# A change to a kernel

A Trainium2 kernel in raw Bass. Each change is traced through the code before it is run; then its result is given, and at the end why.

## The inputs

From the reference program:

~~~python
D_MODEL = 1024
BATCH = 1
SEQ = 256
DEPTH = 2
CHUNK = 64
MEM_LEN = 256
Q_BLOCK = 128
N_MIXERS = 2
DA_HEADS = 6
DA_HEAD_DIM = 64
DA_WIDTH = DA_HEADS * 2 * DA_HEAD_DIM
HG_HEADS = 6
HG_KEY_DIM = 128
HG_VAL_DIM = 128
HG_KEY_WIDTH = HG_HEADS * HG_KEY_DIM
HG_VAL_WIDTH = HG_HEADS * HG_VAL_DIM
MEM_HEADS = 4
MEM_HEAD_DIM = 64
MEM_WIDTH = MEM_HEADS * MEM_HEAD_DIM
MIX_WIDTH = DA_WIDTH + MEM_WIDTH
D_FF_DENSE = 2816
N_EXPERTS = 8
TOP_K = 2
D_FF_EXPERT = 3584
EPS = 1e-6
MASK_VALUE = -1e30
N_A = (DEPTH + 1) // 2
N_B = DEPTH // 2
F32 = jnp.float32
RET_HEADS = 4
RET_DK = 256
RET_DV = 512
RET_CHUNK = 128
MLA_HEADS = 8
MLA_NOPE = 128
MLA_ROPE = 64
MLA_V = 128
MLA_Q_RANK = 256
MLA_KV_RANK = 256
ATTN_Q_BLOCK = 128
MOBA_HEADS = 16
MOBA_DH = D_MODEL // MOBA_HEADS
MOBA_BLOCK = 256
MOBA_TOPK = 3
MOBA_Q_CHUNK = 32
ROPE_THETA = 10000.0
LN_EPS = 1e-5
RMS_EPS = 1e-6
NEG = -1e30
DN_ALPHA = (2.0 * DEPTH) ** 0.25
DN_BETA = (8.0 * DEPTH) ** -0.25
N_ODD = DEPTH // 2
def setup_inputs(seed=0):
    out = dict(first_inputs(seed))
    for name, value in second_inputs(seed + 1).items():
        if name != "x":
            out[name + "_2"] = value
    for name, value in third_inputs(seed + 2).items():
        if name != "x":
            out[name + "_3"] = value
    return out
def setup_inputs(seed=0):
    import zlib
    import numpy as np
    out = dict(_drawn_inputs(seed))
    spreads = {}
    factors = {'a_mem_norm': 8.0,
     'b_out_norm': 3.324,
     'b_mem_norm': 8.0,
     'q_norm_even_2': 8.0,
     'kv_norm_even_2': 8.0,
     'norm_post_3': 2.958,
     'mlstm_conv_b_3': 2.692}
    for name, (base, spread) in spreads.items():
        noise = np.random.default_rng([zlib.crc32(name.encode()), seed]).standard_normal(out[name].shape)
        drawn = base * np.exp(spread * noise) if base else spread * noise
        out[name] = __import__('jax').numpy.asarray(drawn.astype(out[name].dtype))
    for name, factor in factors.items():
        out[name] = (out[name] * factor).astype(out[name].dtype)
    return out
~~~

## The kernel

This version passes the check below. Parts that the changes do not touch are left out, as marked.

~~~python
from contextlib import ExitStack, contextmanager
import numpy as np
import concourse.bass as bass
from concourse import mybir
F32 = mybir.dt.float32
F32R = mybir.dt.float32r
I32 = mybir.dt.int32
U32 = mybir.dt.uint32
ACT = mybir.ActivationFunctionType
ALU = mybir.AluOpType
AX_X = mybir.AxisListType.X
ds = bass.ds
P = 128
S = 256
TT = S // P
D = 1024
DC = D // P
SLOTS = 3
SLOT = 4096
STAGE_SEMS = (range(148, 190), range(190, 232))
NEG = -1e30
def alibi_slopes(n):
    return 2.0 ** (-8.0 * np.arange(1, n + 1) / n)
def constant_arrays():
# ... lines 25 to 31 left out
    causal = np.where(t[None, :] <= t[:, None], 0.0, NEG)
# ... lines 33 to 43 left out
    for half in (64, 32, 16, 8, 4, 2, 1):
# ... lines 45 to 55 left out
    half = np.zeros((P, P))
# ... lines 57 to 64 left out
    c["freq"] = np.stack([np.repeat(ret[:64], 2), np.repeat(ret[64:], 2), np.tile(ang, 4)], 1)
# ... lines 66 to 68 left out
    c["experts"] = np.tile(np.arange(8.0), (P, 1))
# ... lines 70 to 98 left out
        self.eng, self.sem, self.n = eng, sem, 0
# ... lines 100 to 106 left out
    def sem(self, name):
        s = self.stack.enter_context(self.nc.semaphore(name, num=self.sems[self.n]))
        self.n += 1
        return s
# ... lines 111 to 127 left out
    half = nk // 2
# ... lines 129 to 139 left out
    r.acc, r.n, r.tiles, r.rows, r.loads, r.bias = acc, n, tiles, rows, loads or whole, bias
# ... lines 141 to 154 left out
def grouped_loads(w, nk, outer, inner, pick):
    def loads(p):
# ... lines 157 to 165 left out
class Stream:
# ... lines 167 to 194 left out
        m.slot = (r.first + j) % SLOTS
# ... lines 196 to 198 left out
        m.bank, m.before = group % SLOTS, i + group // SLOTS
        m.halves = i * (per * r.parts) + (r.halves + j * r.parts)
# ... lines 201 to 204 left out
    def load(self, sp, r, i, j):
        m = self.place(r, i, j)
        if nonzero(m.uses):
            sp.wait_ge(self.k.panel_used, m.number - (SLOTS - 1))
        for dst, src in (r.loads(m.p) if r.kind != "experts" else r.expert_loads(i + j // r.per_turn, j % r.per_turn)):
            sp.dma_start(dst(self.k.ring[:, m.slot, :]), src).then_inc(self.k.panel_loaded[m.slot], 16)
    def load_range(self, sp, a, b):
        while a < b:
            r, p = self.flat[a]
            n = min(r.count - p, b - a)
            trips = n // r.per_turn if n >= 2 * r.per_turn and a >= SLOTS else 0
            if trips:
                with sp.Fori(0, trips) as i:
                    for j in range(r.per_turn):
                        self.load(sp, r, i, p + j)
            for m in range(trips * r.per_turn, n):
                self.load(sp, r, 0, p + m)
            a += n
    def ahead(self, sp):
        i = self.at
        nxt = self.starts[i + 1] if i + 1 < len(self.starts) else len(self.flat)
        end = min(nxt + SLOTS, len(self.flat))
# ... lines 227 to 229 left out
        self.load_range(sp, self.starts[i] + SLOTS, end)
    def round_weights(self, act, m, halves=(0, 1)):
        k = self.k
        for h in halves[0:m.r.parts]:
            if h == 0:
                act.wait_ge(k.panel_loaded[m.slot], m.landed)
# ... lines 236 to 238 left out
            elif h == 0:
                if nonzero(m.panels_before):
                    act.wait_ge(k.panel_used, m.panels_before)
            elif nonzero(m.number):
                act.wait_ge(k.panel_used, m.number)
            b = (m.buffer + h) % 2
            src = m.r.part_view(k.ring[:, m.slot, :], m.j, h)
            k.nc.scalar.activation(self.part(k.w_hi, b, m), src, ACT.Copy).then_inc(k.hi_ready, 1)
    def rest_of_weights(self, dve, m, halves=(0, 1)):
        k = self.k
        for h in halves[0:m.r.parts]:
            dve.wait_ge(k.hi_ready, m.halves + (h + 1))
            b = (m.buffer + h) % 2
            src = m.r.part_view(k.ring[:, m.slot, :], m.j, h)
# ... lines 253 to 257 left out
    def each(self, eng, r, body):
        trips = r.count // SLOTS if r.count >= 2 * SLOTS and r.acc == 1 and r.group >= SLOTS and r.parts == 2 else 0
        if trips:
            with eng.Fori(0, trips) as i:
                for j in range(SLOTS):
                    body(self.place(r, i, j))
        for p in range(trips * SLOTS, r.count):
# ... lines 265 to 273 left out
    def each_with_next(self, eng, runs, prepare, body, side, evict_first=False):
        for step in side.get(0, ()):
            step()
        self.open_stage(prepare)
        for step in side.get(1, ()):
            step()
        for n, r in enumerate(runs):
            trips = (r.count - 1) // SLOTS if r.count > 2 * SLOTS and r.acc == 1 and r.group >= SLOTS and r.parts == 2 else 0
            if side:
                trips = 0
            if trips:
                with eng.Fori(0, trips) as i:
                    for j in range(SLOTS):
                        prepare(self.place(r, i, j + 1))
                        body(self.place(r, i, j))
            for p in range(trips * SLOTS, r.count):
                if p + 1 < r.count:
                    prepare(self.place(r, 0, p + 1))
                elif n + 1 < len(runs):
                    prepare(self.place(runs[n + 1], 0, 0))
                elif not evict_first:
# ... lines 295 to 298 left out
                for step in side.get(r.first - runs[0].first + p + 2, ()):
                    step()
    def products(self, pe, m, by_chunk=False):
        k, nc, r = self.k, self.k.nc, m.r
        begins, ends = m.j % r.acc == 0, m.j % r.acc == r.acc - 1
        if not r.split:
            pe.wait_ge(k.panel_loaded[m.slot], m.landed)
# ... lines 306 to 309 left out
        for h in range(max(r.parts, 1)):
# ... lines 311 to 315 left out
            else:
                rounds = ((None, ((k.ring[:, m.slot, 0:nk * width].rearrange("p (k c) -> p k c", k=nk), src),)),)
            for o in range(width // P if kind == "F" else r.tiles):
                if r.kind == "R":
                    out = k.ps[:, 2 * m.bank, 0:S]
                elif kind == "F":
                    at = (h * (width // P) + o) * (r.n if r.acc == 1 else 512)
                    out = k.ps[:, 2 * m.bank + at // 512, at % 512:at % 512 + r.n]
                elif r.kind == "FT":
# ... lines 325 to 332 left out
                for n, c in ((n, c) for n in range(len(rounds)) for c in range(nk)):
# ... lines 334 to 341 left out
                    for i, (w, x) in enumerate(passes):
                        if r.kind == "R":
                            lhs, rhs = (k.w_hi, k.w_lo)[n][:, b, c * width:c * width + P], x[:, c, :]
                        elif kind == "F":
# ... lines 346 to 352 left out
                if r.bias is not None and closes and kind == "T":
                    row = r.bias(m.p) if r.kind == "FT" else r.bias(m.p)[:, at:at + width]
# ... lines 355 to 358 left out
    def stage(self, name, side=None, extra=(), source=(), features=None, norm=False, heads=None,
              first_turns=0, last_turns=0, spare="six"):
# ... lines 361 to 367 left out
        with stage(k, name) as st:
            extra_loaded = st.sem("extra_loaded") if extra else None
            steps = side(st) if side else {}
            if features:
                first = self.place(runs[0], 0, 0).bank
                banks = [2 * ((first + 1 + i // 2) % SLOTS) + i % 2 for i in range(4)]
                turn, high, low, self.features_split = features_of(k, st, banks, *features)
                for c in range(DC):
                    steps.setdefault("act", {}).setdefault(0, []).append(lambda c=c: high(c))
                    steps.setdefault("dve", {}).setdefault(0, []).append(lambda c=c: low(c))
# ... lines 378 to 381 left out
            if source:
                source_high = st.sem("source_high")
                self.source_split = st.sem("source_split")
                for q in range(len(source)):
                    steps.setdefault("act", {}).setdefault(q, []).append(lambda q=q: high_parts(q))
                    steps.setdefault("dve", {}).setdefault(q, []).append(lambda q=q: low_parts(q))
# ... lines 388 to 394 left out
            def low_parts(q):
                values, high, low = source[q]
                for i, at in quads(q):
                    if at.start < values.shape[1]:
                        nc.vector.wait_ge(source_high, 2 * q + i + 1)
                        nc.vector.tensor_tensor(low[:, at, :], values[:, at, :], high[:, at, :].bitcast(F32),
# ... lines 401 to 406 stand in the diff
                if extra:
                    sp.wait_ge(extra_loaded, 16 * len(extra))
                for step in steps.get("sp", ()):
                    step()
            @st.block.tensor
            def _(pe):
                beside = steps.get("pe")
                turn_identity(k, first_turns, 7)
                for step in (beside or {}).get(0, ()):
                    step()
                if features:
                    for c in range(DC):
                        turn(c)
                for r in runs:
                    if not beside and not features:
                        self.each(pe, r, lambda m: self.products(pe, m))
                        continue
                    for p in range(r.count):
                        self.products(pe, self.place(r, 0, p), by_chunk=features and r is runs[0] and p == 0)
                        if not beside:
                            continue
                        for step in beside.get(r.first - runs[0].first + p + 2, ()):
                            step()
                if last_turns and spare == "six":
                    turn_identity(k, last_turns, 6)
                elif last_turns and spare == "unused":
                    used = [self.place(runs[-1], 0, i).bank for i in range(2)]
                    turn_identity(k, last_turns, 2 * next(b for b in range(SLOTS) if b not in used))
                elif last_turns:
                    panels = [(r, p) for r in runs for p in range(r.count)]
                    m = self.place(panels[-3][0], 0, panels[-3][1])
                    pe.wait_ge(k.group_read[m.bank], m.before + 1)
                    turn_identity(k, last_turns, 2 * m.bank)
            @st.block.scalar
            def _(act):
                self.each_with_next(act, runs, lambda m, halves=(0, 1): self.round_weights(act, m, halves),
                                    lambda m: evict(act, m, "act"), steps.get("act", {}))
            @st.block.vector
            def _(dve):
                self.each_with_next(dve, runs, lambda m, halves=(0, 1): self.rest_of_weights(dve, m, halves),
                                    lambda m: evict(dve, m, "dve"), steps.get("dve", {}), evict_first=norm)
            if "pool" in steps:
                @st.block.gpsimd
                def _(pool):
                    for step in steps["pool"]:
                        step()
        self.at += 1
def turn_identity(k, n, bank):
    for _ in range(n):
        k.nc.tensor.transpose(k.ps[:, bank, 0:P], k.ident[:, :], k.ident[:, :])
def to_features(dst, c0=0, func=ACT.Copy, chunks=4, bias=None, scale=1.0):
    def evict(nc, banks, p):
        flat = banks.rearrange("p b n -> p (b n)")
        if bias is None:
            return nc.scalar.activation(dst[:, ds(p * 4 + c0, chunks), :].rearrange("p c n -> p (c n)"),
                                        flat[:, 0:chunks * dst.shape[2]], func, scale=scale)
        n = dst.shape[2]
        for c in range(chunks):
            last = nc.scalar.activation(dst[:, ds(p * 4 + (c0 + c), 1), :].rearrange("p c n -> p (c n)"),
# ... lines 466 to 468 left out
def to_tokens(dst, f0=0, width=512):
    def evict(nc, banks, p):
        return nc.scalar.activation(dst[:, :, ds(p * 512 + f0, width)], banks[:, :, 0:width], ACT.Copy)
# ... lines 472 to 477 left out
def half_features(dst, func=ACT.Copy, bias=None, scale=1.0):
    def evict(nc, bank):
        if bias is None:
            return nc.scalar.activation(dst.rearrange("p c n -> p (c n)"), bank, func, scale=scale)
        for c in range(2):
            last = nc.scalar.activation(dst[:, c, :], bank[:, c * S:(c + 1) * S], func, bias=bias(c))
        return last
    return evict
def half_tokens(dst):
    def evict(nc, bank):
        return nc.scalar.activation(dst, bank.rearrange("p (t n) -> p t n", t=TT), ACT.Copy)
# ... lines 489 to 498 left out
def features_of(k, st, banks, x, out, gain=None, shift=None):
    nc = k.nc
    turned, high_ready, split = st.sem("turned"), st.sem("high_ready"), st.sem("features_split")
# ... lines 502 to 508 left out
    def turn(c):
# ... lines 510 to 515 left out
        last.then_inc(turned, 1)
    def high(c):
        if shifts_first(c):
            if c % 2:
                return
            nc.scalar.wait_ge(turned, pair(c))
# ... lines 522 to 527 left out
        nc.scalar.wait_ge(turned, pair(c))
# ... lines 529 to 549 left out
def layer_scales(k, st, halves, w_gain, w_bias, moments=True):
# ... lines 551 to 580 left out
    def roots():
# ... lines 582 to 584 left out
    return {"act": {0: [request], last_: [roots]},
            "dve": {first: [lambda: half_sums(0)], last_: [lambda: half_sums(1), normalise]}}, normed
def layer_then_rms_scales(k, st, halves, w_gain, w_bias):
    nc = k.nc
    steps, normed = layer_scales(k, st, halves, w_gain, w_bias)
    squares_summed, rms_ready, rms_scale = st.sem("squares_summed"), st.sem("rms_ready"), st.sem("rms_scale")
    run_ = k.stream.jobs[k.stream.at][0]
    bank = k.stream.place(run_, 0, halves[1]).bank
    free = [b for b in range(2 * SLOTS + 2) if b // 2 != bank][0:2 * TT]
# ... lines 594 to 617 left out
def scales_of(k, st, eps=1e-6):
# ... lines 619 to 628 left out
    def first_half():
        nc.vector.wait_ge(squares_summed, 1)
        nc.vector.tensor_scalar(k.stat[:, 4:6], k.stat[:, 0:2], 1.0 / D, eps, ALU.mult, ALU.add).then_inc(half_ready, 1)
    def roots():
# ... lines 633 to 638 left out
    def scales():
# ... lines 640 to 644 left out
    return squares, first_half, roots, scales
def residual_scales(k, st):
    squares, first_half, roots, scales = scales_of(k, st)
# ... lines 648 to 651 left out
        k.nc.scalar.wait_ge(k.group_read[m.bank], m.before + 1)
        squares(half, k.x, junk)
    return {"act": {2: [lambda: added(0)], 3: [lambda: added(1), roots]}, "dve": {2: [first_half], 3: [scales]}}
def input_scales(k, st):
# ... lines 656 to 666 stand in the diff
    return evict
def router_steps(k, st, v, x, gain_row):
    nc = k.nc
    rows_turned = st.sem("rows_turned")
    steps = scaled_tokens(k, st, x, gain_row)
# ... lines 672 to 688 left out
def normed_features(k, name, x, out, gain=None, shift=None, eps=1e-6, second=None, zeros=None):
    nc = k.nc
    with stage(k, name) as st:
# ... lines 692 to 707 left out
        def _(act):
# ... lines 709 to 715 left out
            for c in range(DC):
# ... lines 717 to 727 left out
        def _(dve):
# ... lines 729 to 740 left out
            for c in range(DC):
# ... lines 742 to 748 left out
                elif shift is None:
# ... lines 750 to 754 left out
        def _(pe):
            if gain is not None:
                pe.wait_ge(scaled, TT)
            for c in range(DC):
# ... lines 759 to 763 left out
def feature_norm(k, name, x, heads, per, out, tmp, eps, pieces, center=False, gain=None, one_gain=None, shift=None,
                 gate=None):
    nc = k.nc
    with stage(k, name) as st:
# ... lines 768 to 828 left out
        def _(dve):
            o = Order(dve, dve_order)
            def finish(p):
# ... lines 832 to 835 left out
                dst = of(out, p) if plain else of(x, p)
                if one_gain is None:
                    last = nc.vector.tensor_tensor(dst, of(x, p), spread(root(p), p), ALU.mult)
                else:
                    assert per == 1
                    h = h1 - h0
                    last = nc.vector.scalar_tensor_tensor(dst.rearrange("p h g n -> p (h g) n"),
# ... lines 843 to 872 left out
def head_steps(k, st, parts, gain, tmp, gate=None):
# ... lines 874 to 956 left out
    u.causal = causal
# ... lines 958 to 962 left out
def attention(k, name, groups, work, last_turns=0, scaled=True):
    nc = k.nc
    units = []
    for g, (us, r0, dv, dst, gate) in enumerate(groups):
# ... lines 967 to 973 left out
    with stage(k, name) as st:
# ... lines 975 to 980 left out
        def _(pe):
            for s in range(n_units + 3):
# ... lines 983 to 991 left out
                if 2 <= s <= n_units + 1:
# ... lines 993 to 999 left out
                    for b, rows, first_token, to in u.blocks:
                        for t, at, n in sorted(u.tiles):
                            if t * P < first_token:
                                continue
                            turned = k.ps[0:rows, 2 + m % 2, to + t * P - first_token:to + (t + 1) * P - first_token]
# ... lines 1005 to 1025 left out
        def _(dve):
# ... lines 1027 to 1079 left out
            def outputs(m):
                u, g, _, is_last = units[m]
                if is_last and groups[g][4] is not None:
                    _, r0, dv, dst, gate = groups[g]
# ... lines 1084 to 1094 left out
        def _(act):
            for s in range(n_units + 4):
# ... lines 1097 to 1117 left out
                if s >= 4:
                    m = s - 4
                    u, g, _, is_last = units[m]
                    if is_last and groups[g][4] is None:
                        _, r0, dv, dst, _ = groups[g]
                        act.wait_ge(values_done, m + 1)
                        nc.scalar.activation(dst, k.ps[r0:r0 + dv, 4 + g % 2, 0:S], ACT.Copy).then_inc(out_read, 1)
# ... lines 1125 to 1137 left out
        f0, half = (c - gu) * 4, rows(c) // 2
# ... lines 1139 to 1149 left out
    r.gu, r.tiles, r.experts, r.rows = gu, tiles, experts, rows
    return r
def modulation_sums(k, st, w, v):
    nc = k.nc
    loaded = [nc.alloc_semaphore(f"ada_loaded{i}") for i in range(3)]
# ... lines 1155 to 1178 left out
def swiglu(k, name, x, h_in, hidden, gated, raw, weight=None, extra=(), beside=None, features=None):
    nc, stream = k.nc, k.stream
# ... lines 1181 to 1199 left out
    with stage(k, name) as st:
# ... lines 1201 to 1205 left out
        squares, first_half, roots, scales = scales_of(k, st)
        x_added = st.sem("x_added")
        @st.block.sync
        def _(sp):
            for dst, src in extra:
                sp.dma_start(dst, src).then_inc(extra_loaded, 16)
            stream.ahead(sp)
            if extra:
                sp.wait_ge(extra_loaded, 16 * len(extra))
# ... lines 1215 to 1318 left out
TURNED_ROOM = S * 2 // (TURNED_RANK + 1)
REST = TURNED_ROOM - P
# ... lines 1321 to 1341 left out
def plan_routed(k, v):
# ... lines 1343 to 1360 left out
    half = lambda pair_: tuple(x.rearrange("p c (s n) -> p (c s) n", s=2)[:, 0:DC, :] for x in pair_)
    picked_one = (one_tile("picked_one_hi", 14336, 8), one_tile("picked_one_lo", 15360, 8))
    v.picked = {1: (half(k.h), picked_one)}
    both = pair("picked_both", 14336, 16)[:, :, 0:TURNED_ROOM]
    v.turned = (both[:, 0:DC, :], both[:, DC:2 * DC, :])
# ... lines 1366 to 1388 left out
def routed_experts(k, v, x, final_gain):
    nc, stream = k.nc, k.stream
# ... lines 1391 to 1452 left out
        before = used_before(g, h)
# ... lines 1454 to 1473 left out
    with stage(k, "experts") as st:
# ... lines 1475 to 1479 left out
        turned, slots_ready = st.sem("turned"), st.sem("slots_ready")
# ... lines 1481 to 1484 left out
        half_loaded = [[nc.alloc_semaphore(f"half_loaded{s}_{h}") for h in range(2)] for s in range(SLOTS)]
# ... lines 1486 to 1503 left out
        def _(sp):
            sp.wait_ge(order_ready, 1)
            numbers = {}
            for g, (e, c) in enumerate(order):
# ... lines 1508 to 1511 left out
                if g < SLOTS:
                    sp.wait_ge(k.panel_used, m.number - (SLOTS - 1))
                src = r.gate_up[:, ds(expert * GATE_PANELS + c, 1), :] if c < GATE_PANELS else \
                    r.down[:, ds(expert * DOWN_PANELS + (c - GATE_PANELS), 1), :]
                for h in range(2):
                    cols = slice(h * (SLOT // 2), (h + 1) * (SLOT // 2))
                    if g >= SLOTS:
                        sp.wait_ge(k.lo_ready, r.halves + 2 * (g - SLOTS) + h + 1)
                    sp.dma_start(k.ring[:, m.slot, cols].unsqueeze(1),
                                 src[:, :, cols]).then_inc(half_loaded[m.slot][h], 16)
            sp.wait_ge(picks_made, all_fills)
            sp.dma_start(k.rows[:, 0, :], final_gain).then_inc(final_loaded, 16)
            nxt = stream.starts[stream.at + 1]
            stream.load_range(sp, nxt, min(nxt + SLOTS, len(stream.flat)))
            sp.wait_ge(final_loaded, 16)
        @st.block.tensor
        def _(pe):
# ... lines 1529 to 1555 left out
            def turn_one_hot(e):
# ... lines 1557 to 1567 left out
                last.then_inc(turned, 1)
# ... lines 1569 to 1662 left out
            def down(e, c):
# ... lines 1664 to 1675 left out
                for h in range(2):
                    pe.wait_ge(k.lo_ready, r.halves + 2 * g + h + 1)
                    w_hi, w_lo = (w.rearrange("p (f n) -> p f n", f=2) for w in (high(g, h), low(g, h)))
                    for ff in range(2):
                        f = f0 + 2 * h + ff
                        for t in range(n):
                            at = slice(t * P, min((t + 1) * P, room(e)))
                            rows = at.stop - at.start
                            if turned_rank(e) and t == 1:
                                for d in range(2):
                                    cols = slice(d * 512, (d + 1) * 512)
                                    y = k.ps[:, 6 + d, :]
                                    both = lambda: nc.tensor.matmul(y[0:2 * REST, :], v.hidden_rest[:, f, :],
# ... lines 1689 to 1753 left out
        def _(act):
            def split(g, h):
                act.wait_ge(half_loaded[stream.place(r, 0, g).slot][h], 16 * (g // SLOTS + 1))
# ... lines 1757 to 1837 left out
            def turned_slots(e):
                act.wait_ge(turned, gathered(e) + 1)
# ... lines 1840 to 1919 left out
        def _(dve):
# ... lines 1921 to 2035 left out
            top = k.small[:, 0:16].rearrange("p (t e) -> p t e", t=TT)
            index = k.small_u[:, 0:16].rearrange("p (t e) -> p t e", t=TT)
            index_f = k.small[:, 16:32].rearrange("p (t e) -> p t e", t=TT)
            w = k.small[:, 32:40].rearrange("p (t e) -> p t e", t=TT)
            second = k.small[:, 40:56].rearrange("p (t e) -> p t e", t=TT)
# ... lines 2041 to 2046 left out
            for t in range(TT):
                o(nc.vector.tensor_scalar(v.chosen[:, t, :], k.experts, index_f[:, t, 0:1], None, ALU.is_equal))
                o(nc.vector.tensor_scalar(second[:, t, :], k.experts, index_f[:, t, 1:2], None, ALU.is_equal))
            nc.vector.tensor_tensor(v.chosen, v.chosen, second, ALU.add).then_inc(chosen_ready, 1)
            dve.wait_ge(places_ready, 1)
            o(nc.vector.scalar_tensor_tensor(v.counts, k.ps[:, 0, 16:24], 8.0, k.experts, ALU.mult, ALU.subtract))
# ... lines 2053 to 2056 left out
            o(nc.vector.tensor_tensor(v.rank_of, by_column(v.ranks), by_row(k.experts), ALU.is_equal))
            o(nc.vector.tensor_tensor(v.grid, v.rank_of, by_column(k.experts), ALU.mult))
# ... lines 2059 to 2072 left out
            for t in range(TT):
                o(nc.vector.tensor_scalar(k.expert_weights[:, t, :], k.experts, index_f[:, t, 0:1], w[:, t, 0:1],
# ... lines 2075 to 2151 left out
def load(k, name, pairs):
    with stage(k, name) as st:
        loaded = st.sem("loaded")
        @st.block.sync
        def _(sp):
            for dst, src in pairs:
                sp.dma_start(dst, src).then_inc(loaded, 16)
            sp.wait_ge(loaded, 16 * len(pairs))
# ... lines 2160 to 2162 left out
def plan_block1(k, w):
# ... lines 2164 to 2175 left out
    v.k_tok, v.tmp_b, v.work_b = a(14464, 2, 768), a(16000, 6), a(17536, 6)
    v.ada_parts = [a(2048, 2, 512), a(3072, 2, 512), a(0, 2, 512)]
    v.ada_sums = a(17536, 6, 512)
    plan_routed(k, v)
    v.mem_pairs = [(k.pair_part("mem_a_hi", 4096, 8), k.pair_part("mem_a_lo", 12288, 8)),
# ... lines 2181 to 2191 stand in the diff
                                                     half_features(v.qk[:, 6:8, :]))),
           run("F", w["a_w_in"], 1024, k.h, to_features(v.qk, 8)),
           run("T", w["a_w_in"], 1536, k.h, to_tokens(v.v_tok)),
           run("FT", w["a_w_in"], 2048, k.h, by_halves(half_tokens(v.v_tok[:, :, 512:768]),
                                                       half_features(v.qm, scale=0.125)), halves="TF")])
# ... lines 2197 to 2199 left out
    s.add([run("F", wb, 0, k.h, to_features(v.q)),
           run("FT", wb, 512, k.h, by_halves(half_features(v.q[:, 4:6, :]), half_tokens(v.fz[:, :, 0:256])),
               halves="FT"),
           run("T", wb, 1024, k.h, to_tokens(v.fz, 256)), run("T", wb, 1536, k.h, to_tokens(v.i_tok)),
           run("FT", wb, 2048, k.h, by_halves(half_tokens(v.i_tok[:, :, 512:768]),
                                              half_features(v.g[:, 0:2, :], ACT.Silu)), halves="TF"),
           run("F", wb, 2560, k.h, to_features(v.g, 2, ACT.Silu)),
           run("F", wb, 3072, k.h, to_features(v.qm_b, chunks=2, scale=0.125), width=256)])
    s.add([run("T", w["b_w_out"], 0, v.cat_parts[1:], add_to_residual(k.x), on="dve", count=2, pieces=lambda p: 0)])
    s.add([run("R", w["moe_router"], 0, k.h, router_rows(v.logit_rows), width=EXPERTS, tiles=1)])
    s.add([routed_run(w["moe_w_gate_up"], w["moe_w_down"])])
# ... lines 2211 to 2223 stand in the diff
        order, columns_ready = st.sem("order"), st.sem("columns_ready")
        mean_ready, root_ready = st.sem("mean_ready"), st.sem("root_ready")
        @st.block.sync
        def _(sp):
# ... lines 2228 to 2238 stand in the diff
            for i, name in enumerate(("a_lam_q1", "a_lam_k1", "a_lam_q2", "a_lam_k2")):
                act.dma_start(lam[:, i, :], w[name].flatten().partition_broadcast(P)).then_inc(k.lam_loaded, 16)
            act.wait_ge(mean_ready, 1)
            nc.scalar.activation(k.stat[:, 4:6], k.stat[:, 2:4], ACT.Sqrt).then_inc(root_ready, 1)
            k.stream.round_weights(act, first_panel, (0,))
        @st.block.tensor
        def _(pe):
            pe.wait_ge(ident_loaded, 16)
            turn_identity(k, 24, 0)
        @st.block.vector
        def _(dve):
# ... lines 2250 to 2253 left out
            o(nc.vector.memset(k.small[:, :], 0.0))
# ... lines 2255 to 2265 left out
            dve.wait_ge(ident_loaded, 16)
            for t in range(TT):
                nc.vector.tensor_scalar(k.diag[:, t, :], k.ident[:, :], k.stat[:, 6 + t:7 + t], None, ALU.mult)
            dve.wait_ge(columns_loaded, 16)
# ... lines 2270 to 2276 stand in the diff
    high_b, low_b = v.mem_pairs[1]
    second_high, second_split = st.sem("second_high"), st.sem("second_split")
    gain = lambda i: column(k, "b_mem_norm", i)
    def chunk(c):
        return k.ps[:, banks[c // 2], (c % 2) * S:(c % 2 + 1) * S]
    def high():
        for c in range(DC):
            nc.scalar.wait_ge(k.stream.features_split, 2 * (c // 2) + 2)
            nc.scalar.activation(high_b[:, c, :], chunk(c), ACT.Identity, scale=gain(c)).then_inc(second_high, 1)
    def low():
        for c in range(DC):
            nc.vector.wait_ge(second_high, 2 * (c // 2) + 2)
            nc.vector.scalar_tensor_tensor(low_b[:, c, :], chunk(c), gain(c), high_b[:, c, :].bitcast(F32), ALU.mult,
                                           ALU.subtract).then_inc(second_split, 1)
    lam, lam_order = v.lam_in, st.sem("lam_order")
    lam_sums, lam_exps = st.sem("lam_sums"), st.sem("lam_exps")
    def lambda_sums():
        o = Order(nc.vector, lam_order)
        nc.vector.wait_ge(k.lam_loaded, 64)
        for i in range(2):
            o(nc.vector.tensor_tensor(lam[:, 2 * i, :], lam[:, 2 * i, :], lam[:, 2 * i + 1, :], ALU.mult))
            o(nc.vector.tensor_reduce(k.small[:, i:i + 1], lam[:, 2 * i, :], AX_X, ALU.add))
        nc.vector.memset(k.small[:, 4:5], 0.0).then_inc(lam_sums, 1)
    def lambda_exps():
        nc.scalar.wait_ge(lam_sums, 1)
        nc.scalar.activation(k.small[:, 2:4], k.small[:, 0:2], ACT.Exp).then_inc(lam_exps, 1)
    def lambda_of():
        o = Order(nc.vector, lam_order)
        o.n = 4
        nc.vector.wait_ge(lam_exps, 1)
# ... lines 2307 to 2320 stand in the diff
    for h in range(MEM_HEADS):
        r = 64 * (h % 2)
        u = unit([(qm[r:r + 64, h // 2, :], km[r:r + 64, h // 2, :])],
                 lambda b, h=h: vm[:, b, h * 64:(h + 1) * 64])
        groups.append(([u], r, 64, cat[r:r + 64, 6 + h // 2, :], None))
    return groups
def hgrn_gates(k, v):
    nc = k.nc
    with stage(k, "hgrn_gates") as st:
# ... lines 2330 to 2344 left out
        def _(pe):
            for i in range(24):
                last = nc.tensor.matmul(k.ps[:, 6, i:i + 1], ada_sums[:, i * P:(i + 1) * P], k.ones[:, 0:1],
# ... lines 2348 to 2355 left out
            turn_identity(k, 30, 7)
# ... lines 2357 to 2369 left out
def hgrn_attention(k, v):
    nc = k.nc
    n = HEADS1 * TT
    with stage(k, "hgrn_attention") as st:
# ... lines 2374 to 2382 left out
        def _(pe):
# ... lines 2384 to 2423 left out
            turn_identity(k, 22, 0)
# ... lines 2425 to 2473 left out
                    decay(m + 1)
                mask(m)
def block1(k, w, c, v):
    nc, s = k.nc, k.stream
# ... lines 2478 to 2484 stand in the diff
        us = []
        for m in range(2):
            r = 64 * m
            us.append(unit([(v.qk[r:r + 64, h, :], v.qk[r:r + 64, 6 + h, :])],
                           lambda b, h=h: v.v_tok[:, b, h * P:(h + 1) * P],
                           mask=v.alibi[:, h, :], causal=True, factor=k.neg_lam[:, :] if m else None))
        groups.append((us, 0, P, v.cat[:, h, :], None))
    attention(k, "diff_attention", groups + memory_groups(k, v.qm, v.km[0], v.vm[0], v.cat), v.work)
    s.stage("out_a", heads=lambda st: head_steps(k, st, v.cat_parts, column(k, "a_subln"), v.tmp), side=lambda st: residual_scales(k, st), norm=True, last_turns=36, spare="unused")
# ... lines 2494 to 2501 left out
    s.stage("out_b", heads=lambda st: head_steps(k, st, v.cat_parts, column(k, "b_out_norm"), v.tmp_b, v.g), side=lambda st: residual_scales(k, st), norm=True, last_turns=34, spare="unused",
            extra=[(v.gain_row, w["moe_norm"].partition_broadcast(P))])
    s.stage("router", features=(k.x, k.h, lambda i: column(k, "moe_norm", i)),
            side=lambda st: router_steps(k, st, v, k.x, v.gain_row), extra=[(v.slot_numbers, c["slots"])])
# ... lines 2506 to 2510 left out
def rows_of_eight(w, width=512):
    def loads(p):
        c0, k0 = (p // 3) * width, (p % 3) * 8
        return [(lambda slot, h=h: slot[:, h * 4 * width:(h + 1) * 4 * width].rearrange("p (k c) -> p k c", k=4),
                 w[(k0 + 4 * h) * P:(k0 + 4 * h + 4) * P, c0:c0 + width].rearrange("(k p) c -> p k c", p=P))
                for h in range(2)]
    return loads
def plan_block2(k, w):
# ... lines 2519 to 2522 left out
    v.angle, v.turned, v.cos, v.sin = a(12288, 3), k.xn.rearrange("p t (c n) -> p (t c) n", n=S)[:, 0:4, :], a(18432, 3), a(19200, 3)
# ... lines 2524 to 2533 left out
    def twice(p):
        src = wi[:, 6656:6720].rearrange("(k p) c -> p k c", p=P)
        return [(lambda slot, h=h: slot[:, 0:DC * P].rearrange("p (k c) -> p k c", k=DC)[:, :, h * 64:(h + 1) * 64],
                 src) for h in range(2)]
    s.add([run("F", wi, 0, k.h, to_features(v.rq), count=2), run("F", wi, 1024, k.h, to_features(v.rk), count=2),
# ... lines 2539 to 2541 left out
           run("F", wi, 6656, k.h, to_features(v.kpe, chunks=1), width=P, loads=twice)])
# ... lines 2543 to 2547 left out
    s.add([run("F", wi, 6720, k.h, to_features(v.mg, func=ACT.Silu), count=2),
           run("F", uq, 0, v.mq, to_features(v.qn, scale=scale), count=2, nk=2, loads=split(uq, 192, 0, 128, 4)),
           run("F", uq, 0, v.mq, to_features(v.qpe, scale=scale), nk=2, loads=split(uq, 192, 128, 192, 8)),
           run("F", ukv, 0, v.mkv, to_features(v.kn), count=2, nk=2, loads=split(ukv, 256, 0, 128, 4)),
           run("T", ukv, 0, v.mkv, to_tokens(v.vm), count=2, nk=2, loads=split(ukv, 256, 128, 256, 4))])
# ... lines 2553 to 2555 left out
    s.add([run("T", None, 0, v.cat_parts[0][1:], add_to_residual(k.x, DN_ALPHA), on="dve", count=6, acc=3,
               loads=rows_of_eight(w["w_out_even_2"]), source=lambda p: v.cat_parts[p % 3][1:],
# ... lines 2558 to 2566 left out
def rotation_tables(k, st, w, v):
# ... lines 2568 to 2582 left out
    def angles():
        nc.vector.wait_ge(positions_loaded, 16)
        o(nc.vector.tensor_copy(v.cos[:, 0, :], k.pos[:, :]))
        for j in range(3):
            o(nc.vector.tensor_scalar(v.angle[:, j, :], v.cos[:, 0, :], k.freq[:, j:j + 1], None, ALU.mult))
# ... lines 2588 to 2605 left out
def rotation(k, st, pieces, partner, cos, sin, turned, first, tables_ready=None):
# ... lines 2607 to 2622 left out
    def rotate_(i):
# ... lines 2624 to 2635 left out
        nc.vector.tensor_tensor(grouped(turned[:, 0:n, :]), grouped(banks), tabled(sin), ALU.mult).then_inc(turned_used, 1)
# ... lines 2637 to 2639 left out
        nc.vector.tensor_tensor(x, x, turned[:, 0:n, :], ALU.add).then_inc(rotated, 1)
    return {"pe": {first + i + 2: [lambda i=i: turn(i)] for i in range(len(pieces))},
            "dve": {first + i + 2: [lambda i=i: rotate_(i)] for i in range(len(pieces))}}
def even_steps(k, st, w, v):
    tables, tables_ready = rotation_tables(k, st, w, v)
    pieces = [(x[:, 4 * (i % 2):4 * (i % 2) + 4, :], i) for i, x in enumerate((v.rq, v.rq, v.rk, v.rk))]
    steps = rotation(k, st, pieces, k.pair_rot, v.cos[:, 0:2, :], v.sin[:, 0:2, :], v.turned, 6, tables_ready)
    return {"act": tables["act"], "pe": steps["pe"], "dve": {**tables["dve"], **steps["dve"]}}
def odd_steps(k, st, v):
    pieces = [(x[:, 4 * (i % 2):4 * (i % 2) + 4, :], i) for i, x in enumerate((v.q2, v.q2, v.k2, v.k2))]
    return rotation(k, st, pieces, k.half_rot, v.cos[:, 2:3, :], v.sin[:, 2:3, :], v.turned, 1)
def latent_norm(k, st, v):
# ... lines 2652 to 2654 left out
    ones, root = k.diag[:, 0, :], k.norm_row[:, 0:512]
    halves = v.mq_mkv.rearrange("p (h g) n -> p h g n", h=2)
    def prepare():
        nc.vector.tensor_scalar(ones, k.ones[:, :], 1.0 / (2 * P), None, ALU.mult).then_inc(ones_ready, 1)
    def squares():
        nc.scalar.activation(v.qm_squares, v.mq_mkv, ACT.Square).then_inc(squared, 1)
    def sums():
        nc.tensor.wait_ge(ones_ready, 1)
        nc.tensor.wait_ge(squared, 1)
        for h in range(2):
            for g in range(2):
                last = nc.tensor.matmul(k.ps[:, 6, h * S:(h + 1) * S], ones, v.qm_squares[:, 2 * h + g, :],
                                        start=(g == 0), stop=(g == 1))
        last.then_inc(sums_ready, 1)
    def roots():
# ... lines 2670 to 2683 left out
def retention_norm(k, st, v, latent_root_ready):
# ... lines 2685 to 2694 left out
    def prepare():
        nc.vector.tensor_scalar(k.ones_n[:, :], k.ones[:, :], 1.0 / (4 * P), None, ALU.mult).then_inc(ones_ready, 1)
# ... lines 2697 to 2721 left out
    def roots(h):
# ... lines 2723 to 2735 left out
def mla_steps(k, st, v):
# ... lines 2737 to 2739 left out
    prepare, sums, centre, squares, square_sums, roots, finish, root_ready = retention_norm(k, st, v, lat_root_ready)
# ... lines 2741 to 2763 left out
    pe[end].insert(0, lambda: k.nc.tensor.wait_ge(root_ready, RET_HEADS))
# ... lines 2765 to 2810 left out
def block2(k, w, c, v, extra=()):
# ... lines 2812 to 2823 left out
    s.stage("out_even", source=v.cat_parts, first_turns=26, last_turns=72,
            side=lambda st: layer_scales(k, st, (2, 5), w["ln_g_2"][0], w["ln_b_2"][0])[0])
# ... lines 2826 to 2833 left out
    s.stage("out_odd", source=[v.cat2_parts], extra=extra, first_turns=26, last_turns=96,
            side=lambda st: layer_then_rms_scales(k, st, (0, 1), w["ln_g_2"][1], w["ln_b_2"][1]))
# ... lines 2836 to 2864 left out
    def F(c0, dst, key, func=ACT.Identity, count=1, chunks=4, width=512, first=0):
        return run("F", wi, c0, k.h, to_features(dst, func=func, chunks=chunks, bias=biased(key, first)), count=count,
                   width=width)
    def T(c0, dst, row_, count=1, width=512):
# ... lines 2869 to 2912 left out
    steps, at = {}, 0
# ... lines 2914 to 2918 left out
def causal_conv(k, st, x_pad, out, taps, key, work, rounds, counts, bias=None, ready=None):
    n = out.shape[1]
    engine, sems = k.nc.vector, {}
# ... lines 2922 to 2927 left out
    def step(tap, c):
        w = column(k, key, tap * n + c)
        src = x_pad[:, c, tap:tap + S]
        if ready and (tap, c) == min((t, d) for t, d in order if d == c):
            ready(engine, c)
        if tap == 0:
            if bias is None:
                ins = engine.tensor_scalar(out[:, c, :], src, w, None, ALU.mult)
            else:
                ins = engine.tensor_scalar(out[:, c, :], src, w, bias(c), ALU.mult, ALU.add)
        else:
            if (tap - 1, c) in position:
                engine.wait_ge(tap_done, position[(tap - 1, c)] + 1)
            ins = engine.scalar_tensor_tensor(out[:, c, :], src, w, out[:, c, :], ALU.mult, ALU.add)
        ins.then_inc(tap_done, 1)
    return {"dve": spread_over([lambda tc=tc: step(*tc) for tc in order], counts)}, sems
def lstm_fields(k, v):
    f = Fields()
    small = k.lstm
# ... lines 2947 to 2951 left out
def decay_steps(k, st, v):
# ... lines 2953 to 2968 left out
    def sums():
# ... lines 2970 to 2972 left out
        nc.tensor.matmul(k.ps[:, 6, 4:8], k.upper[:, :], lf[:, 4:8], start=False, stop=True).then_inc(sums_ready, 1)
# ... lines 2974 to 3066 left out
    nc, stream = k.nc, k.stream
# ... lines 3068 to 3071 left out
    steps, done = causal_conv(k, st, v.qk_pad, v.qk, QK_CONV, "conv", [(c, 0, QK_CONV) for c in range(16)], 4,
                              [(4, 10), (5, 10), (6, 10), (7, 10), (8, 8), (9, 8), (10, 8)], ready=ready)
# ... lines 3074 to 3084 left out
    for engine, more in decay_steps(k, st, v).items():
# ... lines 3086 to 3088 left out
def conformer_conv(k, st, v, u_pad, work, counts, ready=None):
    steps, done = causal_conv(k, st, u_pad, v.u, CONF_K, "dw", work, len(work), counts,
                              bias=lambda i: column(k, "conf_dw_b_3", i), ready=ready)
    return {**steps, "done": done}
def wide_norm(k, st, x, heads, per, out, tmp, gain, gate, shift=None, eps=1e-5):
# ... lines 3094 to 3117 left out
    def prepare():
        nc.vector.tensor_scalar(k.ones_n[:, :], k.ones[:, :], 1.0 / (per * P), None, ALU.mult).then_inc(ones_ready, 1)
# ... lines 3120 to 3136 left out
    def roots():
        nc.scalar.wait_ge(squares_ready, 1)
        nc.scalar.activation(root, all_of(first), ACT.Sqrt, bias=k.eps(eps)).then_inc(root_ready, 1)
    n.roots = roots
# ... lines 3141 to 3159 left out
        for half in range(2):
# ... lines 3161 to 3166 left out
    nc, stream = k.nc, k.stream
# ... lines 3168 to 3219 left out
def compressed_keys(k, v):
    nc = k.nc
    with stage(k, "compressed_keys") as st:
        ready, turned, hidden_ready = st.sem("ready"), st.sem("turned"), st.sem("hidden_ready")
        @st.block.tensor
        def _(pe):
# ... lines 3226 to 3229 left out
            last.then_inc(turned, 1)
# ... lines 3231 to 3242 left out
        def _(dve):
            dve.wait_ge(turned, 1)
# ... lines 3245 to 3263 left out
    steps = {2 * b + p + 2: [lambda b=b, p=p: add(b, p)] for b in (1, 2) for p in range(2)}
# ... lines 3265 to 3279 left out
def gated_end(k, st, v, out):
    nc = k.nc
    steps = gate_gains(k, st, v)
    squares_summed, mean_ready, root_ready = st.sem("squares_summed"), st.sem("mean_ready"), st.sem("root_ready")
    gained, scale_ready, x_done = st.sem("gained"), st.sem("scale_ready"), st.sem("x_done")
    stored = nc.alloc_semaphore("stored")
# ... lines 3286 to 3327 left out
def block3(k, w, c, v, out):
    s = k.stream
    s.stage("in_lstm", last_turns=14, spare="third", features=(k.x, k.h, lambda i: k.c_cols[:, 16 + i:17 + i], lambda i: k.c_cols[:, 8 + i:9 + i]),
            side=lambda st: qk_conv(k, st, v))
# ... lines 3332 to 3339 left out
    cmp_mask = k.cmp_mask[:, :].rearrange("p (t n) -> p t n", t=TT)
# ... lines 3341 to 3355 left out
def build(nc, w, c, out, parts=(1, 2, 3)):
# ... lines 3357 to 3372 left out
    k.ident, k.ones, k.upper = sb("ident", [P, P]), sb("ones", [P, P]), sb("upper", [P, P])
    k.pair_rot, k.half_rot = sb("pair_rot", [P, P]), sb("half_rot", [P, P])
    k.ones_n, k.causal, k.freq = sb("ones_n", [P, P]), sb("causal", [P, TT * S]), sb("freq", [P, 3])
    k.cmp_mask, k.experts = sb("cmp_mask", [P, TT * 15]), sb("experts", [P, 8])[:, :]
# ... lines 3377 to 3381 left out
    k.small, k.small_u = sb("small", [P, 64]), sb("small_u", [P, 16], U32)
# ... lines 3383 to 3389 left out
    k.ps = nc.alloc_psum_tensor("ps", [P, 8, 512], F32)
    k.stages, k.used_sems = 0, None
    k.panel_used = nc.alloc_semaphore("panel_used")
    k.panel_loaded = [nc.alloc_semaphore(f"panel_loaded{i}") for i in range(SLOTS)]
    k.hi_ready, k.lo_ready = nc.alloc_semaphore("hi_ready"), nc.alloc_semaphore("lo_ready")
    k.first_half_used = nc.alloc_semaphore("first_half_used")
    k.group_read = [nc.alloc_semaphore(f"group_read{i}") for i in range(SLOTS)]
    k.stream = Stream(k)
# ... lines 3398 to 3401 left out
        k.stream = Stream(k)
# ... lines 3403 to 3449 left out
~~~

## The check

Each version is built for the chip and then run in the instruction-level simulator with its race detector on. The run must end, and the outputs must be finite and agree with the reference within bounds. A version can fail by a data race, a semaphore race, a deadlock, NaN or inf, wrong values, a read of memory that it has not written, or a refusal by the build. The simulator fills memory that was never written with NaN and refuses most reads of bytes that still belong to an earlier tile.

## Change 1, to the kernel above

~~~diff
--- before.py
+++ after.py
@@ -401,6 +401,8 @@
                                                 ALU.subtract).then_inc(self.source_split, 1)
             @st.block.sync
             def _(sp):
+                for step in steps.get("sp_first", ()):
+                    step()
                 for dst, src in extra:
                     sp.dma_start(dst, src).then_inc(extra_loaded, 16)
                 self.ahead(sp)
@@ -656,11 +658,9 @@
     squares, first_half, roots, scales = scales_of(k, st)
     junk = lambda t: k.ps[:, 6 + t, :]
     def both():
-        k.nc.scalar.wait_ge(k.x_loaded, 16)
         squares(0, k.x, junk)
         squares(1, k.x, junk)
-    return {"act": {2: [both], 3: [roots]},
-            "dve": {2: [first_half], 3: [scales]}}
+    return {"act": {2: [both, roots]}, "dve": {2: [first_half, scales]}}
 def router_rows(rows):
     def evict(nc, banks, p):
         return nc.scalar.activation(rows, banks[0:EXPERTS, 0, 0:S], ACT.Copy)
@@ -2181,11 +2181,16 @@
                    (k.pair_part("mem_b_hi", 14336, 8), k.pair_part("mem_b_lo", 16384, 8))]
     v.cat_parts = (v.cat, k.pair_part("cat_hi", 4096, 8), k.pair_part("cat_lo", 2048, 8))
     s = k.stream
+    def column_halves(kv):
+        def half(h):
+            return (lambda slot: slot.rearrange("p (k c) -> p k c", k=DC)[:, :, h * 256:(h + 1) * 256],
+                    kv.rearrange("(k p) c -> p k c", p=P)[:, :, h * 256:(h + 1) * 256])
+        return lambda p: [half(0), half(1)]
     runs = []
     for i, m in enumerate("ab"):
         kv = w[f"{m}_w_mem_kv"]
         runs.append(run("FT", kv, 0, v.mem_pairs[i], by_halves(half_features(v.km[i]), half_tokens(v.vm[i])),
-                        halves="FT"))
+                        halves="FT", loads=column_halves(kv)))
     s.add(runs)
     s.add([run("F", w["a_w_in"], 0, k.h, to_features(v.qk, scale=0.125)),
            run("F", w["a_w_in"], 512, k.h, by_halves(half_features(v.qk[:, 4:6, :], scale=0.125),
@@ -2211,13 +2216,9 @@
     return v
 def setup(k, w, c, v):
     nc = k.nc
-    small = [(k.ones, "ones"), (k.upper, "upper"), (k.causal, "causal"),
-             (k.pair_rot, "pair_rot"), (k.half_rot, "half_rot"), (k.freq, "freq"), (k.cmp_mask, "cmp_mask"),
-             (k.experts, "experts")]
     lam = v.lam_in
     first_panel = k.stream.place(k.stream.jobs[0][0], 0, 0)
-    k.x_loaded, k.small_loaded = nc.alloc_semaphore("x_loaded"), nc.alloc_semaphore("small_loaded")
-    k.small_arrays, k.lam_loaded = len(small), nc.alloc_semaphore("lam_loaded")
+    k.lam_loaded = nc.alloc_semaphore("lam_loaded")
     with stage(k, "setup") as st:
         mem_loaded, ident_loaded = st.sem("mem_loaded"), st.sem("ident_loaded")
         columns_loaded = st.sem("columns_loaded")
@@ -2228,11 +2229,7 @@
             for t in range(TT):
                 sp.dma_start(v.mem_tok[:, t, :], w["mem"][t * P:(t + 1) * P, :]).then_inc(mem_loaded, 16)
             sp.dma_start(k.ident[:, :], c["ident"]).then_inc(ident_loaded, 16)
-            k.stream.load_range(sp, 0, 2)
-            sp.dma_start(k.x[:, :, :], w["x"].rearrange("(t p) d -> p t d", p=P)).then_inc(k.x_loaded, 16)
-            for dst, name in small:
-                sp.dma_start(dst[:, :], c[name]).then_inc(k.small_loaded, 16)
-            k.stream.load_range(sp, 2, SLOTS)
+            k.stream.load_range(sp, 0, 1)
         @st.block.scalar
         def _(act):
             act.dma_start(k.cols[:, 0:N_COLS], w["columns"]).then_inc(columns_loaded, 16)
@@ -2270,7 +2267,7 @@
             at = COL["a_subln"]
             nc.vector.tensor_scalar(k.cols[:, at:at + 1], k.cols[:, at:at + 1], 1.0 - LAM_INIT, None,
                                     ALU.mult).then_inc(columns_ready, 1)
-def second_memory(k, st, v, steps):
+def second_memory(k, st, w, c, v, steps):
     nc = k.nc
     first = k.stream.place(k.stream.jobs[0][0], 0, 0)
     banks = [2 * ((first.bank + 1 + i // 2) % SLOTS) + i % 2 for i in range(4)]
@@ -2307,14 +2304,26 @@
         o(nc.vector.tensor_tensor(k.neg_lam[:, 0:1], k.small[:, 3:4], k.small[:, 2:3], ALU.subtract))
         o(nc.vector.tensor_scalar(k.neg_lam[:, 0:1], k.neg_lam[:, 0:1], LAM_INIT, None, ALU.subtract))
         o(nc.vector.tensor_copy(k.neg_lam[:, 1:2], k.neg_lam[:, 0:1]))
+    small = [(k.ones, "ones"), (k.upper, "upper"), (k.causal, "causal"),
+             (k.pair_rot, "pair_rot"), (k.half_rot, "half_rot"), (k.freq, "freq"), (k.cmp_mask, "cmp_mask"),
+             (k.experts, "experts")]
+    x_loaded, small_loaded = st.sem("x_loaded"), st.sem("small_loaded")
+    def requests():
+        k.stream.load_range(nc.sync, 1, 2)
+        nc.sync.dma_start(k.x[:, :, :], w["x"].rearrange("(t p) d -> p t d", p=P)).then_inc(x_loaded, 16)
+        k.stream.load_range(nc.sync, 2, SLOTS)
+        for dst, name in small:
+            nc.sync.dma_start(dst[:, :], c[name]).then_inc(small_loaded, 16)
+    steps["act"][2].insert(0, lambda: nc.scalar.wait_ge(x_loaded, 16))
     steps["act"][2].insert(0, lambda_exps)
     steps["dve"][2].insert(0, lambda_sums)
-    steps["dve"][3].append(lambda_of)
+    steps["dve"][3] = [lambda_of]
     steps["act"].setdefault(1, []).append(high)
     steps["dve"].setdefault(1, []).append(low)
     steps["dve"][0] = [lambda: k.stream.rest_of_weights(nc.vector, first, (0,))]
     steps["pe"] = {2: [lambda: nc.tensor.wait_ge(second_split, DC)]}
-    steps["sp"] = [lambda: nc.sync.wait_ge(k.small_loaded, 16 * k.small_arrays)]
+    steps["sp_first"] = [requests]
+    steps["sp"] = [lambda: nc.sync.wait_ge(small_loaded, 16 * len(small))]
     return steps
 def memory_groups(k, qm, km, vm, cat):
     groups = []
@@ -2478,7 +2487,7 @@
     s.stage("mem_kv", extra=[(v.alibi.rearrange("p c n -> p (c n)"), c["alibi"]),
                              (k.c_cols[:, 0:8], w["c_3"].flatten().rearrange("(k p) -> p k", p=P))],
             features=(v.mem_tok, v.mem_pairs[0], lambda i: column(k, "a_mem_norm", i)),
-            side=lambda st: second_memory(k, st, v, input_scales(k, st)))
+            side=lambda st: second_memory(k, st, w, c, v, input_scales(k, st)), last_turns=14, spare="unused")
     s.stage("in_a", features=(k.x, k.h, lambda i: column(k, "a_norm_mix", i)))
     groups = []
     for h in range(HEADS1):
~~~

### Trace

1. The hunks in order.
 - `stage` sync block: new `sp_first` steps ahead of the `extra` DMAs.
 - `input_scales`: the `x_loaded` wait leaves `both`; `roots` and `scales` move from key 3 to key 2 (`k.stat`, PSUM banks 6 and 7).
 - `plan_block1`: `column_halves` gives the two mem_kv runs two DMAs per panel, on `panel_loaded[slot]`.
 - `setup`: `small`, `k.x_loaded` and `k.small_loaded` go; SP loads panel 0 only.
 - `second_memory`: takes `w, c`; `requests` loads panel 1, `k.x`, panel 2 and eight constants, with stage semaphores `x_loaded` and `small_loaded`; `dve[3]` is replaced.
 - `block1`: mem_kv gains `last_turns=14, spare="unused"`, which are PE transposes into one PSUM bank.

2. `column_halves` shapes. `slot.rearrange("p (k c) -> p k c", k=DC)` on 4096 elements gives [128, 8, 512], and half h takes columns 256h to 256h+255. The source is 1024 rows by 512 columns, because K and V are each `MEM_WIDTH` 256, viewed as [128, 8, 512] and sliced the same way. The sides match and together fill the slot in (k c) order. The partition stays in dim 0. `kv` is a function argument, so the loop variable is not captured late.

3. Do two DMAs on one semaphore break the landing count? `load` adds 16 per pair that `r.loads` returns, so slot 0 reaches 32. The computation of `m.landed` is left out. `twice`, `grouped_loads` and `rows_of_eight` already use custom load lists, and the first and last of the three return two pairs, so the bookkeeping has to admit a list of two pairs, though the line is not visible. If `landed` is 32, only both full completions meet it, which is what the Trainium skill's DMA page asks of a wait. This place stays slightly open.

4. Who loads the first three panels now? `setup` runs `load_range(sp, 0, 1)`, which serves its `round_weights(act, first_panel, (0,))`. In mem_kv, `load_range(nc.sync, 1, 2)` and `(2, SLOTS)` follow. Each has n = 1 and a < SLOTS, so `trips` is 0 and no loop is opened. These are the first uses of slots 1 and 2, so the `panel_used` wait does not apply. `self.ahead` then starts at starts[0]+3 = 3 and ends at 2+3 = 5. Panel 3 waits `panel_used` 1 and panel 4 waits 2, both reached in this stage. No panel is missed or loaded twice.

5. Can SP block before it issues what others await? `requests` contains no wait, so panel 1, x and panel 2 all go out at once. The final `steps["sp"]` waits 16*8 = 128 on `small_loaded`, matching eight increments of 16. Every constant has landed before the stage ends, as before. In the printed part of mem_kv, `ident` is read, and it comes from `setup`; `ones`, `causal` and the rest are not read there.

6. Names. In `second_memory`, `c` is rebound only inside `chunk`, `high` and `low`, each a scope of its own, so `c[name]` in `requests` reads the dictionary. `side(st)` runs before the blocks are traced, so `sp_first` exists when it is fetched. No visible reader of `k.x_loaded` or `k.small_loaded` remains.

7. Step order at key 2. ACT has `lambda_exps`, the wait on `x_loaded`, `both`, `roots`. DVE has `lambda_sums`, `first_half`, `scales`. `lambda_exps` needs `lam_sums`, which DVE raises first. `first_half` needs one squares sum; `roots` comes after `both`; `scales` is last on DVE. Each hand-over goes forward, so there is no cycle. `dve[3] = [lambda_of]` drops only the list entry that held nothing else after the move; `o.n = 4` still matches the four counted operations of `lambda_sums`.

8. Does the earlier `scales` overwrite `k.diag` while PE still turns the memory tokens with it? The body is left out, but DVE reaches key 2 only after its key 0 `low(c)` steps, which need the chunks already turned. The turning reads are over by then, and the reuse is ordered.

9. Now the new transposes. After both products PE evaluates `used = [self.place(runs[-1], 0, i).bank for i in range(2)]`. The last run is "b" with one panel. Panel a is group 0, bank pair 0 (banks 0 and 1). Panel b is group 1, pair 1. Index 1 of a one-panel run is the group after it, pair 2. So `used` is [1, 2], and `next(...)` gives 0. The transposes write `k.ps[:, 0, 0:P]`, the bank holding panel a's feature half. For a final run of two panels the expression protects the last two groups; here it protects panel b and a group that does not exist yet.

10. Has ACT finished reading bank 0 by then? ACT's order in `each_with_next`, with `trips` 0 because `side` is set, is: key 0 and `open_stage`, key 1 (`high`), `prepare(panel 1)`, then `body(panel 0)`, whose `half_features(v.km[0])` reads bank 0, then key 2. The question is which PE wait needs something ACT does after `body(panel 0)`.

11. PE's waits after panel a's products, one at a time. The key 2 step waits `second_split` 8, raised by DVE `low`, which depends on ACT's key 1 `high`; that is before the eviction. Panel b needs `panel_loaded[1]` or `lo_ready` for its halves, which come from DVE after `hi_ready`, raised by ACT's `prepare(panel 1)`; also before the eviction. A bank wait for panel b concerns `group_read[1]`, not `group_read[0]`, and it is that bank's first group. The branch for "unused" has no wait, while the third branch has `pe.wait_ge(k.group_read[m.bank], m.before + 1)`. No printed wait puts PE behind ACT's read of bank 0.

12. Is it the same quadrant and bank? The transposes write 128 partitions and 128 columns of bank 0; the eviction reads 512 columns of bank 0 on 128 partitions. The Trainium skill's PSUM page makes a TensorE write and a ScalarE read of one bank and quadrant a collision unless synchronised. In time, panel b's matmuls probably outlast the eviction, so values might be right in many runs, but that is duration, not order. The lines inside `products` that are left out could hold a further wait; by the slot scheme it would name panel b's own pair.

13. Remaining: the squares write junk to banks 6 and 7, apart from bank 0. The x DMA goes to `k.x`, awaited on ACT before `both`. Both close.

14. Weighing: the loads, names and step moves hold on what is printed. The fault met first is the set of 14 transposes into bank 0 with nothing ordering them after ACT's eviction of panel a. The forecast is a data race report in mem_kv, with doubt only over unseen waits in `products`.

Verdict before the run: it fails with a data race (chance of passing: 21 in 100).

### Result

The version failed with a data race.

~~~text
PsumBankConflict: PSUM bank conflict (core 0): PE WRITE(ps) and the earlier Activation READ(ps) both use PSUM bank 0, partitions 0-31, and nothing orders them: the earlier instruction is Activation instruction #27 and engine PE is only synchronized with Activation instructions through #26.
Prior Instruction I-503 : ACT Activation wait:S[panel_used]>=1 out=[dt.float32@arena_set:[[21250, 128], [1, 512]]] in=[dt.float32@ps_set:[[4096, 128], [1, 512]], 0, 1, 0] func=ActivationFunctionType.Copy 
Current Instruction I-448 :  PE Matmult out=[dt.float32@ps_set:[[4096, 128], [1, 128]]] in=[dt.float32@ident_set:[[128, 128], [1, 128]], dt.float32@ident_set:[[128, 128], [1, 128]]] start_tensor_calc=True stop_tensor_calc=True is_transpose=True tile_size=(128, 128) tile_position=(0, 0) 
~~~

## Trying a fix

Steps 9 to 12 found this fault. The PE write, `I-448`, is one of the 14 transposes in bank 0. The earlier read, `I-503`, is ACT's 512-column `half_features(v.km[0])` eviction, ACT #27, while PE knows ACT only through #26. PE needs that group's `group_read` count.

~~~diff
--- before.py
+++ after.py
@@ -2322,5 +2322,6 @@
     steps["dve"].setdefault(1, []).append(low)
     steps["dve"][0] = [lambda: k.stream.rest_of_weights(nc.vector, first, (0,))]
-    steps["pe"] = {2: [lambda: nc.tensor.wait_ge(second_split, DC)]}
+    steps["pe"] = {2: [lambda: nc.tensor.wait_ge(second_split, DC)],
+                   3: [lambda: nc.tensor.wait_ge(k.group_read[first.bank], first.before + 1)]}
     steps["sp_first"] = [requests]
     steps["sp"] = [lambda: nc.sync.wait_ge(small_loaded, 16 * len(small))]
~~~

Key 3 runs on PE after panel b's products and before the transposes, so the wait puts them behind panel a's eviction. That eviction needs only panel a's products and earlier steps, so no cycle forms. The count `first.before + 1` has the form of the third branch. The bank choice for other stages stays as it was. The doubt is a second fault in the moved loads or in the left-out bodies of `roots` and `scales`. Chance of passing: 85 in 100.

The patched version passed the check.

The run confirms that the key 3 wait orders bank 0's transposes after panel a's eviction; the patched version was not run on a chip. It cures the fault. That the count rises with the eviction rested on left-out lines. It gives up any overlap of the transposes with that eviction. The `"unused"` branch still misjudges a last run of one panel and is another place to mend.

## Why change 1 failed

The rule is the one on the Trainium skill's PSUM page: a TensorE write and a ScalarE read of one bank and quadrant need ordering. On a chip an overlap raises PSUM_COLLISION and mostly spoils the read. Before the change no such order was needed here, since the stage asked for no closing `turn_identity` transposes. Whether panel b's matmuls keep the two apart in time is not run.

The trace in hindsight. The trace's verdict was right. Step 9 decided it by evaluating `used` to [1, 2]; steps 10 and 11 then showed that no printed PE wait follows the eviction. The result settles the doubt about left-out lines in `products`. One false step: step 7 says `dve[3] = [lambda_of]` "drops only the list entry". The changed `input_scales` returns only key 2 for `dve`, so the assignment creates key 3 and drops nothing. Step 3 rested on the unseen computation of `m.landed`; the patched version keeps the same two loads, which supports it in the simulator. Step 8 rested on the left-out body of `scales`, and the patched version keeps that move too.

To carry over. When a stage gains filler PE transposes into a bank chosen from the last run's panels, evaluate that choice for the real panel count, and find a PE wait that can pass only after the other engines' last accesses to the chosen bank.
